# A change to a kernel

A Trainium2 kernel in raw Bass. Each change is traced through the code before it is run; then its result is given, and at the end why.

## The inputs

From the reference program:

~~~python
D_MODEL = 1024
BATCH = 1
SEQ = 512
DEPTH = 2
HEAD_DIM = 64
NSA_Q_HEADS = 6
NSA_KV_HEADS = 2
NSA_HPG = NSA_Q_HEADS // NSA_KV_HEADS
NSA_WIDTH = NSA_Q_HEADS * HEAD_DIM
N_BRANCH = 3
NSA_KV_COLS = N_BRANCH * 2 * NSA_KV_HEADS * HEAD_DIM
CMP_BLOCK = 32
CMP_STRIDE = 16
CMP_HIDDEN = 64
SEL_BLOCK = 64
SEL_TOP_N = 16
WINDOW = 512
FORCE_SCORE = 1.0e4
GLA_HEADS = 6
GLA_DK = 32
GLA_DV = 64
GLA_WIDTH = GLA_HEADS * GLA_DV
GLA_GATE_RANK = 16
GLA_GATE_NORM = 16.0
GLA_CHUNK = 64
POOL_WINDOWS = (2, 4, 8, 16)
POOL_GROUPS = 4
POOL_GROUP = 64
POOL_WIDTH = POOL_GROUPS * POOL_GROUP
MIX_WIDTH = NSA_WIDTH + GLA_WIDTH + POOL_WIDTH
SPLIT_SIZES = (NSA_WIDTH, NSA_KV_COLS, NSA_Q_HEADS * N_BRANCH,
               GLA_HEADS * GLA_DK, GLA_HEADS * GLA_DK, GLA_WIDTH, GLA_GATE_RANK, GLA_WIDTH,
               POOL_WIDTH)
P_IN = sum(SPLIT_SIZES)
D_FF = 4 * D_MODEL
ROPE_THETA = 500000.0
ROPE_DIM = HEAD_DIM // 4
Q_BLOCK = 128
SEL_Q_BLOCK = 32
LN_EPS = 1e-5
NA_QC = 16
def setup_inputs(seed=0):
    out = dict(first_inputs(seed))
    for name, value in second_inputs(seed + 1).items():
        if name != "x":
            out[name + "_2"] = value
    return out
def setup_inputs(seed=0):
    import zlib
    import numpy as np
    out = dict(_drawn_inputs(seed))
    spreads = {}
    factors = {'cmp_pos': 8.815,
     'gla_w_gate2': 2.931,
     'gla_b_gate': 8.0,
     'gla_norm_g': 22.282,
     'pool_scale': 25.904,
     'b_sink_2': 8.0}
    for name, (base, spread) in spreads.items():
        noise = np.random.default_rng([zlib.crc32(name.encode()), seed]).standard_normal(out[name].shape)
        drawn = base * np.exp(spread * noise) if base else spread * noise
        out[name] = __import__('jax').numpy.asarray(drawn.astype(out[name].dtype))
    for name, factor in factors.items():
        out[name] = (out[name] * factor).astype(out[name].dtype)
    return out
~~~

## The kernel

This version passes the check below. Parts that the changes do not touch are left out, as marked.

~~~python
from contextlib import ExitStack, contextmanager
import numpy as np
import concourse.bass as bass
from concourse import mybir
F32 = mybir.dt.float32
F32R = mybir.dt.float32r
ALU = mybir.AluOpType
ACT = mybir.ActivationFunctionType
AX = mybir.AxisListType
P = 128
S = 512
D = 1024
DC = D // P
QT = S // P
UNIT = 1024
DEPTH = 2
ALPHA = (2 * DEPTH) ** 0.25
# ... lines 18 to 24 left out
N_PROJ = 21
# ... lines 26 to 28 left out
V_LN = 0
V_RMS = 64
# ... lines 31 to 58 left out
    122: [("read_out", 1)], 123: [("read", 2)], 125: [("silu", 2)], 127: [("read_copy", 2)], 129: [("read_sq", 2)],
    132: [("read_norm", 2)], 135: [("read_out", 2)], 138: [("pools", 0)], 144: [("scores", 0)],
    147: [("values_in", 0)], 149: [("exps", (0, i)) for i in range(5)], 150: [("scores", 1)], 153: [("norm", 0)],
    155: [("values_in", 1)]}
# ... lines 63 to 70 stand in the diff
    return (0, 1, 4, 5, 7)[i] if i < 5 else (i + 1) % 2
def banks_embed(i):
    return (5, 0, 1, 4, 6, 5, 0, 1)[i]
EMB_BANKS = ((6, 7, 5, 0), (1, 4, 6, 7))
def together(width, lag=None):
# ... lines 76 to 78 left out
            order += [(t, k) for t in range(width)]
        if lag is not None and k >= lag:
            order.append((width, k - lag))
# ... lines 82 to 91 stand in the diff
    at, due = 0, []
    n = yield
    while True:
        out_ = []
        for _ in range(n):
            if at < n_tiles * 8 + 8 * part:
# ... lines 98 to 101 left out
                if at <= n_tiles * 8:
                    m, kc = order[at - 1] if at <= len(order) else divmod(at - 1, 8)
                    if kc == 7:
                        out_.append(("unit", m))
                        if turned(m):
                            due.append((m, at + (12 if at <= len(order) else 3)))
                else:
                    b = at - n_tiles * 8
                    if b % 8 == 0:
                        out_.append(("unit", n_tiles + b // 8 - 1))
# ... lines 112 to 117 left out
    at = moved = 0
# ... lines 119 to 125 left out
        for _ in range(n):
# ... lines 127 to 222 left out
class Count:
    def __init__(self, eng):
        self.eng, self.n, self.loops, self.homes = eng, {}, [], []
    def start(self, route):
        self.route, self.i = route, 0
        self.homes = []
    def peek(self):
        return self.route(self.i)
    def at(self, name, back=0, div=1, mult=1):
        v = (self.n.get(name, 0) // div - back) * mult
        for i, per in self.loops:
            k = per.get(name, 0) // div * mult
            if k:
                v = i * k + v
        return v
    def tick(self, name, k=1):
        self.n[name] = self.n.get(name, 0) + k
    def next_tile(self):
        self.b = b = self.peek()
        self.i += 1
        self.tick("tile")
        self.tick(f"used{b}")
        self.homes.append((b, self.n[f"used{b}"]))
        return b
    def skip_tiles(self, n):
        for _ in range(n):
            self.next_tile()
    def wait(self, sem, k=1):
        self.tick(sem.name, k)
        self.eng.wait_ge(sem, self.at(sem.name))
    @contextmanager
    def loop(self, rounds, **per):
        if rounds == 1:
            yield 0
            return
        start = dict(self.n)
        with self.eng.Fori(0, rounds) as i:
            self.loops.append((i, per))
            yield i
            self.loops.pop()
        did = {k: v - start.get(k, 0) for k, v in self.n.items() if v != start.get(k, 0)}
        assert did == per, f"one round adds {did}"
        for k, v in per.items():
            self.n[k] += v * (rounds - 1)
def build(nc, stream, x_t, p_t, small, vecs, tab1, tab_a, tab_b, consts, out):
    n_units = stream.shape[0]
    with ExitStack() as ctx:
        place = [16512]
        def at(name, shape, dt=F32, offset=None):
            size = int(np.prod(shape[1:])) * 4
            if offset is None:
                offset = place[0]
                place[0] += (size + 31) // 32 * 32
            return nc.alloc_sbuf_tensor_at(name, shape, dt, offset=offset)
        def sem(name):
            s = ctx.enter_context(nc.semaphore(name))
            return s
# ... lines 280 to 289 left out
        sq = [at(f"sq{i}", [P, S]) for i in range(2)]
        tmp = [at(f"tmp{i}", [P, S]) for i in range(2)]
        prod = [at(f"prod{i}", [P, S]) for i in range(2)]
        acc = at("acc", [P, S])
        rs = at("rs", [P, S])
        rs_in = at("rs_in", [P, S])
        ident = at("ident", [P, P])
        ones = at("ones", [P, P])
        vec = at("vec", [P, V_N])
        mix_at = place[0]
        mid = at("mid", [P, FF2C, 2, S], F32R)
# ... lines 301 to 361 left out
        bank = [ctx.enter_context(nc.psum_tensor(f"bank{i}", [P, S], F32)) for i in range(8)]
        raw_in = [sem(f"raw_in{i}") for i in range(4)]
        apart_in = sem("apart_in")
        hi_done = sem("hi_done")
        split_done = sem("split_done")
        unit_done = sem("unit_done")
        bank_free = [sem(f"bank_free{i}") for i in range(8)]
        relu_done = sem("relu_done")
        mid_hi, mid_ready = sem("mid_hi"), sem("mid_ready")
        sq_done, acc_done = sem("sq_done"), sem("acc_done")
# ... lines 372 to 377 stand in the diff
        part_made, h_ready = sem("part_made"), sem("h_ready")
        consts_in = sem("consts_in")
        h_in = [sem(f"h_in{i}") for i in range(4)]
# ... lines 381 to 440 left out
        def _(sp):
            c = Count(sp)
            for n in range(n_units):
# ... lines 444 to 448 left out
                if n >= 4:
                    held = max(u for u in range(n) if u not in APART and in_ring(u) == in_ring(n) - 4)
                    sp.wait_ge(unit_done, held + 1)
# ... lines 452 to 457 left out
        def _(pool):
            c = Count(pool)
            pool.dma_start(ident[:, :], consts[0]).then_inc(consts_in, 16)
            pool.dma_start(ones[:, :], consts[1]).then_inc(consts_in, 16)
# ... lines 462 to 465 left out
            def acc_read():
                k = c.n.get("stats", 0)
                if k:
                    pool.wait_ge(stat_done, k)
                c.tick("stats")
            def square_sums():
                acc_read()
                c.wait(pre_done)
                pool.memset(acc[:, :], 0.0).then_inc(acc_done, 1)
                c.wait(acc_done)
                for m in range(DC - 1):
                    c.wait(sq_done)
                    pool.tensor_tensor(acc[:, :], acc[:, :], sq[m % 2][:, :], ALU.add).then_inc(acc_done, 1)
                    c.wait(acc_done)
                c.tick("sq_done")
            def z_sums():
                acc_read()
                for m in range(DC - 1):
                    b = c.next_tile()
                    if m == 0:
                        pool.wait_ge(bank_free[b], c.at(f"used{b}"))
                    if m:
                        pool.wait_ge(bank_free[b], c.at(f"used{b}"))
                        pool.tensor_tensor(acc[:, :], h[:, 0, :] if m == 1 else acc[:, :], h[:, m, :],
# ... lines 490 to 495 stand in the diff
            def window_sums(k):
                a, b = acc[:, :], rs_in[:, :]
                src = proj[:, PU + k, :]
                cur, nxt, w, res = src, a, 1, {}
                for _ in range(2 + 2 * k):
                    pool.tensor_copy(nxt[:, 0:w], cur[:, 0:w])
                    link(pool.tensor_tensor(nxt[:, w:S], cur[:, w:S], cur[:, 0:S - w], ALU.add))
# ... lines 503 to 505 left out
                for e in range(2):
                    r = slice(e * HD, e * HD + HD)
                    ins = pool.tensor_tensor(win[r, :], res[(2, 4, 8, 16)[2 * k + e]][r, :],
                                             tb1[r, T_ICNT + k * S:T_ICNT + k * S + S], ALU.mult)
                link(ins)
                pool.tensor_tensor(src, win[:, :], src, ALU.subtract).then_inc(pooled, 1)
                c.wait(pooled)
            def first_mixers(order):
                c.start(banks_first)
                for stage, k in plan_n(order):
                    if stage == "unit" and k < N_PROJ:
                        b = c.next_tile()
                        if k in ROPED:
                            pool.wait_ge(bank_free[b], c.at(f"used{b}"))
# ... lines 520 to 523 left out
                            pool.tensor_tensor(ap, ap, rt, ALU.add).then_inc(rope_done, 1)
                        elif PU <= ORDER[k] < PU + 2:
                            pool.wait_ge(bank_free[b], c.at(f"used{b}"))
                            window_sums(ORDER[k] - PU)
                    elif stage == "part":
                        c.next_tile()
            def after(units_):
                pool.wait_ge(unit_done, units_)
            ffn, ple = 2 * FF2C + 3 * DC, 2 + DC
            u = 0
            for layer in range(DEPTH):
                if layer:
                    after(u)
                else:
                    pool.wait_ge(raw_in[1], 16)
                pool.dma_start(sm[:, SM_G2:], small[layer, :, SM_G2:]).then_inc(g2_in, 16)
                pool.dma_start(sm[:, 0:SM_G2], small[layer, :, 0:SM_G2]).then_inc(sm_in, 16)
                pool.dma_start(tb1[:, :], tab1).then_inc(tab_in, 16)
# ... lines 542 to 550 stand in the diff
                pool.wait_ge(bank_free[c.b], c.at(f"used{c.b}"))
                link(pool.tensor_tensor(rt, rt, sin, ALU.mult))
                pool.tensor_tensor(ap, ap, rt, ALU.add).then_inc(rotated, 1)
                c.tick("rope")
            def ropes_a():
                c.start(banks_mixer)
                for stage, k in plan_a():
                    if stage == "unit" and k < A_NEED:
                        c.next_tile()
                        if k % A_TILES < A_QK:
                            rope(aq[k // A_TILES % 2][:, k % A_TILES, :], tba[:, A_SIN:A_SIN + S])
                    elif stage == "part":
                        c.next_tile()
            def ropes_b():
                c.start(banks_mixer)
                for stage, k in plan_b():
                    if stage == "unit" and k < len(B_TILES):
                        c.next_tile()
# ... lines 569 to 572 left out
            for layer in range(DEPTH):
# ... lines 574 to 589 left out
                pool.wait_ge(sq_used, DC * (2 * DEPTH + 4 * layer + 3))
# ... lines 591 to 600 left out
        def _(pe):
# ... lines 602 to 607 left out
            def free_tile():
                b = c.next_tile()
                if c.n[f"used{b}"] > 1:
                    pe.wait_ge(bank_free[b], c.at(f"used{b}", back=1))
                return bank[b][:, :]
            def unit(dst, src, chunks, start, stop, ready=None):
                pe.wait_ge(split_done, c.at("unit") + 1)
                for j, kc in enumerate(chunks):
                    if ready is not None:
                        c.wait(ready)
                    mm = piece(dst, c.n.get("unit", 0), kc % 8 * P, src, kc, start and j == 0,
                               stop and j == len(chunks) - 1)
                mm.then_inc(unit_done, 1)
                c.tick("unit")
# ... lines 622 to 625 left out
            def tiles_of(n, src, spread=(range(8),), ready=None):
                for k in range(4):
                    tile(src, spread, *((ready,) if k == 0 else ()))
                with c.loop(n // 4 - 1, unit=4 * len(spread), **TILES4):
                    for k in range(4):
                        tile(src, spread)
            def first_tiles(order, summed=True, before=None):
                u, dst = c.n["unit"], {}
                for t, kc in order:
                    if t == 0:
                        if kc == 7 and summed:
                            pre_sum()
                        c.wait(x_ready)
                    if kc == 0:
                        if before is not None:
                            before(t)
                        dst[t] = free_tile()
                        pe.wait_ge(split_done, u + t + 1)
                    mm = piece(dst[t], u + t, kc * P, x, kc, kc == 0, kc == 7)
                    if kc == 7:
                        mm.then_inc(unit_done, 1)
                        c.tick("unit")
            def read_all():
                pe.wait_ge(bank_free[c.b], c.at(f"used{c.b}"))
                if c.n.get("pairs", 0):
                    pe.wait_ge(ot_ready, c.n["pairs"])
            def stat(added, n, last, made=None):
                c.wait(added, n)
                pe.matmul(bank[2][:, :], ones[:, :], acc[:, :], start=True, stop=False)
                if made is None:
                    read_all()
                else:
                    c.wait(made, DC)
                pe.matmul(bank[2][:, :], ones[:, :], last, start=False, stop=True).then_inc(stat_done, 1)
            def stat_z():
                stat(z_added, DC - 2, h[:, DC - 1, :])
            def stat_sq():
                stat(acc_done, DC, sq[1][:, :], sq_done)
            def stat_chunks():
                for k in range(DC):
                    c.wait(sq_made)
# ... lines 667 to 672 stand in the diff
                pe.matmul(bank[3][:, :], ones[:, :], acc[:, :], start=True, stop=True).then_inc(pre_done, 1)
            def turn(groups, banks=(4, 5)):
                for g in groups:
# ... lines 676 to 678 left out
                    for i, (dst, src) in enumerate(g):
# ... lines 680 to 682 left out
            def ds():
                for n in range(8):
                    t, half = n // 2, n % 2
                    r = slice(half * 64, half * 64 + 64)
                    for hh in range(6):
                        gi, q = hh // 4, hh % 4
                        mm = pe.matmul(bank[(2, 3, 6, 7)[half * 2 + gi]][q * 32:q * 32 + 32, n // 2 * HD:n // 2 * HD + HD],
# ... lines 690 to 713 left out
            def evicted(k):
                b, used = c.homes[k]
                if c.n[f"used{b}"] == used:
                    pe.wait_ge(bank_free[b], used)
# ... lines 718 to 813 left out
            def dense_n(layer, n, order):
# ... lines 815 to 832 left out
                if m < N_PROJ and j == 7 or m >= N_PROJ and n % 8 == 7:
                    mm.then_inc(unit_done, 1)
# ... lines 835 to 839 left out
            def rest_n(layer):
                for m in range(DC):
                    dst = free_tile()
                    for j in range(DC - N_PART):
                        kc, at_ = MIXED[N_PART + j], m * (DC - N_PART) + j
                        if at_ % 8 == 0:
                            pe.wait_ge(split_done, c.at("unit") + 1)
# ... lines 847 to 849 left out
                        if at_ % 8 == 7:
                            mm.then_inc(unit_done, 1)
# ... lines 852 to 855 left out
            for layer in range(DEPTH):
# ... lines 857 to 859 left out
                for stage, k in plan_n(order):
# ... lines 861 to 885 left out
                    elif stage == "read_norm":
# ... lines 887 to 889 left out
                        pe.matmul(bank[6][:, :], tb1[:, T_B64:T_B64 + P], sq[0][:, :], start=True, stop=True).then_inc(go_stat, 1)
# ... lines 891 to 902 left out
                    elif stage == "values":
                        values(layer, k)
                c.tick("pairs", 3)
# ... lines 906 to 925 stand in the diff
                for k in range(4):
                    tile(x)
                with c.loop(FF2C // 2 - 2, unit=4, **TILES4):
                    for k in range(4):
                        tile(x)
                tiles_of(8, mid, (range(0, 8), range(8, 16), range(16, FF2C)), ready=mid_ready)
            def dense(n, n_tiles, part, o, outs0):
                m, kc = BY_THREE[n] if n < len(BY_THREE) else divmod(n, 8)
# ... lines 934 to 939 left out
                if kc == 0:
                    free_tile()
# ... lines 942 to 950 left out
                if own and kc == 7 or not own and n % 8 == 7:
                    mm.then_inc(unit_done, 1)
# ... lines 953 to 955 left out
            def rest(part, n_chunks, o, outs0):
                for m in range(DC):
                    dst = free_tile()
                    for kc in range(part, n_chunks):
                        at_ = m * (n_chunks - part) + kc - part
                        if at_ % 8 == 0:
                            pe.wait_ge(split_done, c.at("unit") + 1)
# ... lines 963 to 965 left out
                    if at_ % 8 == 7:
                        mm.then_inc(unit_done, 1)
# ... lines 968 to 1078 left out
            for layer in range(DEPTH):
# ... lines 1080 to 1088 left out
                for n in range(2):
                    pe.wait_ge(split_done, c.n["unit"] + 1)
                    for j, b in enumerate(EMB_BANKS[n]):
                        pe.wait_ge(bank_free[b], c.n[f"used{b}"])
# ... lines 1093 to 1098 left out
                        else:
                            mm.then_inc(unit_done, 1)
# ... lines 1101 to 1104 left out
                first_tiles(GATED, before=lambda t: pe.wait_ge(emb_read, 8 * layer + 3 + t))
# ... lines 1106 to 1110 left out
        def _(act):
            c = Count(act)
            def split(k=1):
                for _ in range(k):
                    n = c.n.get("split", 0)
                    if n < n_units:
                        if n in APART:
                            c.wait(apart_in, 16)
                        else:
                            act.wait_ge(raw_in[in_ring(n) % 4], c.at("ring", back=-1, div=4, mult=16))
                            c.tick("ring")
                        act.activation(wh[n % 4][:, :], raw_of(n)[:, :], ACT.Copy).then_inc(hi_done, 1)
                        c.tick("split")
            def split_after(d, counts):
                split(counts[d] if d < len(counts) else 1)
# ... lines 1126 to 1128 left out
            def rstd(src, e, dst=rs):
                link(act.activation(dst[:, :], src, ACT.Ln, bias=eps[:, e:e + 1]))
                act.activation(dst[:, :], dst[:, :], ACT.Exp, scale=-0.5).then_inc(rstd_ready, 1)
            def square(k):
                n = c.n.get("sqm", 0)
                if n >= 2:
# ... lines 1135 to 1147 stand in the diff
                    if to_x:
                        act.activation(x[:, k, 0, :], prod[k % 2][:, :], ACT.Identity, bias=bias)
                        c.tick("affine")
# ... lines 1151 to 1156 stand in the diff
                square(k)
                if k == 1:
                    split()
            def unit_over():
                if c.n.get("begun", 0):
                    c.n["begun"] -= 1
# ... lines 1163 to 1171 stand in the diff
            def rms_pre(g, then=None):
                for k in range(DC):
                    pre_chunk(g, k, h_ready)
# ... lines 1175 to 1177 left out
            def rms_post():
                c.wait(stat_done)
                rstd(bank[2][:, :], 1)
            def tile_square(n):
                for k in range(n):
                    c.wait(unit_done)
                    if k < n - 1:
                        split()
                square_of(bank[c.next_tile()][:, :])
                split()
            def square_of(src):
                k = c.n.get("sqs", 0)
                act.wait_ge(acc_done, c.at("acc") + 1)
                act.activation(sq[k % 2][:, :], src, ACT.Square).then_inc(sq_done, 1)
# ... lines 1192 to 1207 left out
            for layer in range(DEPTH):
# ... lines 1209 to 1249 left out
                for stage, k in plan_n(BY_TWO if layer else []):
                    if stage == "unit":
                        c.wait(unit_done)
# ... lines 1253 to 1274 left out
                    elif stage == "read_sq":
                        c.wait(go_copied)
                        act.activation(sq[0][:, :], tmp[0][:, :], ACT.Square).then_inc(go_sq, 1)
# ... lines 1278 to 1301 left out
                        act.wait_ge(o_done, 12 * layer + 4 * k + 4)
                        act.activation(x[:, k, 0, :], bank[7][:, :], ACT.Copy).then_inc(ot_hi, 1)
                for k in range(DC - N_PART):
# ... lines 1305 to 1330 stand in the diff
                def two(i, counts=()):
                    for k in range(2):
                        unit_over()
                        b = c.next_tile()
                        split_after(2 * k, counts)
                        act.wait_ge(bank_free[b], c.at(f"used{b}"))
                        act.activation(tmp[k][:, :], tmp[k][:, :], ACT.Silu).then_inc(gate_made, 1)
                        c.wait(unit_done)
                        c.next_tile()
                        split_after(2 * k + 1, counts)
                        c.wait(pair_made)
                        act.activation(mid[:, i * 2 + k, 0, :], prod[k][:, :], ACT.Copy).then_inc(mid_hi, 1)
                c.start(banks_gated)
                two(0, AFTER_NORM)
                two(1)
                with c.loop(FF2C // 2 - 2, split=4, ring=4, unit_done=4, pair_made=2, **TILES4) as i:
# ... lines 1347 to 1356 left out
            def rest(n_units):
                for m in range(DC):
                    b = c.next_tile()
                    ended = (m + 1) * n_units % 8 == 0
                    if ended:
                        c.wait(unit_done)
                    act.wait_ge(bank_free[b], c.at(f"used{b}"))
# ... lines 1364 to 1436 left out
            for layer in range(DEPTH):
# ... lines 1438 to 1450 left out
                def emb_out(n, j):
                    if j < 3:
                        act.wait_ge(emb_made, 6 * layer + 3 * n + j + 1)
                    else:
                        c.wait(unit_done)
# ... lines 1456 to 1466 left out
                for k in range(DC):
# ... lines 1468 to 1470 left out
                    act.wait_ge(bank_free[b], c.at(f"used{b}"))
                    act.activation(tmp[k % 2][:, :], tmp[k % 2][:, :], ACT.Sigmoid).then_inc(gate_made, 1)
# ... lines 1473 to 1477 left out
                if layer < DEPTH - 1:
                    rms_pre(g + 64)
        @block.vector
        def _(dve):
            c = Count(dve)
            def split(k=1):
                for _ in range(k):
                    n = c.n.get("hi_done", 0)
                    if n < n_units:
                        c.wait(hi_done)
                        dve.tensor_tensor(low_of(n)[:, :], raw_of(n)[:, :], wh[n % 4][:, :].bitcast(F32),
                                          ALU.subtract).then_inc(split_done, 1)
            def split_after(d, counts):
                split(counts[d] if d < len(counts) else 1)
            def link(ins):
                ins.then_inc(dve_step, 1)
                c.wait(dve_step)
            def free(ins):
                ins.then_inc(bank_free[c.next_tile()], 1)
# ... lines 1497 to 1511 stand in the diff
                                             ALU.mult, ALU.mult).then_inc(normed, 1)
                scaled(0)
                scaled(1)
                for k in range(DC):
                    if k + 2 < DC:
# ... lines 1517 to 1526 stand in the diff
                                         x[:, k, 0, :].bitcast(F32), ALU.mult, ALU.subtract).then_inc(x_ready, 1)
                if k:
                    both = 2 if k == 1 else 1
                    c.wait(sq_made, both)
                    dve.tensor_tensor(acc[:, :], sq[0][:, :] if k == 1 else acc[:, :], sq[k % 2][:, :],
                                      ALU.add).then_inc(sq_used, both)
                    c.wait(sq_used, both)
                if k == 1:
                    split()
            def residual(g, pre=None, then=None):
                c.wait(rstd_ready)
                def part(k):
                    dve.scalar_tensor_tensor(prod[k % 2][:, :], y[:, k, :], vec[:, g + k:g + k + 1], rs[:, :],
                                             ALU.mult, ALU.mult).then_inc(part_made, 1)
                def add(k):
                    c.wait(part_made)
                    dve.tensor_tensor(h[:, k, :], h[:, k, :], prod[k % 2][:, :], ALU.add).then_inc(h_ready, 1)
                part(0)
                add(0)
# ... lines 1546 to 1557 left out
            def unit_over():
                if c.n.get("begun", 0):
                    c.n["begun"] -= 1
                else:
                    c.wait(unit_done)
            def begin():
                c.wait(unit_done)
                split()
                c.tick("begun")
                c.wait(rstd_ready)
# ... lines 1568 to 1570 left out
            def copy_tile_sq(dst, n):
                for k in range(n):
                    c.wait(unit_done)
# ... lines 1574 to 1583 left out
            def gate_sum(layer, i):
# ... lines 1585 to 1591 left out
                dve.tensor_tensor_scan(gt[0][0:w, i, :], tb1[0:w, T_RESET:T_RESET + S], tmp[i][0:w, :], 0.0,
                                       ALU.mult, ALU.add).then_inc(gk_done, 1)
            def settled():
                dve.wait_ge(bank_free[c.b], c.at(f"used{c.b}"))
            def decay(i):
# ... lines 1597 to 1605 left out
                dve.tensor_tensor(b3, last, b3, ALU.subtract).then_inc(gk_done, 1)
            def end(i):
                w, kc = ((128, GK), (64, GKX))[i]
                c.wait(gla_exp)
                ins = dve.tensor_tensor(proj[0:w, kc, :], proj[0:w, kc, :], gt[0][0:w, i, :], ALU.mult)
# ... lines 1611 to 1614 left out
            def states():
                link(dve.memset(st_gla[:, 0, :, :], 0.0))
                c.wait(ds_done)
                for n in range(7):
                    for gi, w in enumerate((128, 64)):
                        ins = dve.scalar_tensor_tensor(
# ... lines 1621 to 1625 left out
            def inside(t):
                c.wait(am_done)
                for hh in range(6):
                    ins = dve.scalar_tensor_tensor(
# ... lines 1630 to 1674 left out
            def read_copy():
                c.wait(go_done)
                dve.tensor_copy(tmp[0][0:64, :], bank[2][0:64, :])
                dve.tensor_copy(tmp[0][64:128, :], bank[3][64:128, :]).then_inc(go_copied, 1)
            def read_out(layer, cc):
# ... lines 1680 to 1684 left out
                dve.tensor_tensor(proj[:, GO + cc, :], tmp[1][:, :], prod[0][:, :], ALU.mult).then_inc(go_out, 1)
                c.wait(go_out)
            def scores(layer, s):
# ... lines 1688 to 1693 left out
                for b in range(2):
                    for g in range(2):
                        dve.tensor_tensor_reduce(
                            out=sc1[s % 2][:, g, b, 0:n], in0=bank[2 + 2 * b + g][:, 0:n], in1=caus, scale=1.0,
                            scalar=-3.0e38, op0=ALU.add, op1=ALU.max, accum_out=mx1[:, s % 3, g, b:b + 1]).then_inc(score_read, 1)
                        c.wait(score_read)
                dve.tensor_scalar(nm1[:, s % 3, :, :], mx1[:, s % 3, :, :], -0.125, None, ALU.mult).then_inc(max_ready, 1)
                if t == 0:
                    for g in range(2):
                        dve.tensor_tensor(scc[:, g, :], bank[4 + g][:, P:2 * P], tb1[:, T_CMP:T_CMP + P],
                                          ALU.add).then_inc(score_read, 1)
# ... lines 1705 to 1709 left out
                    dve.tensor_tensor(four, four, top, ALU.subtract).then_inc(cmax_ready, 1)
# ... lines 1711 to 1750 left out
            for layer in range(DEPTH):
                c.start(banks_first)
                for stage, k in plan_n(BY_TWO if layer else []):
                    if stage == "unit":
                        c.wait(unit_done)
# ... lines 1756 to 1809 left out
                    elif stage == "out_lo":
                        c.wait(ot_hi)
                        dve.tensor_tensor(x[:, k, 1, :], bank[7][:, :], x[:, k, 0, :].bitcast(F32),
                                          ALU.subtract).then_inc(ot_ready, 1)
                for m in range(DC):
                    blocks_ = range(m * (DC - N_PART), (m + 1) * (DC - N_PART))
                    ended = any(at_ % 8 == 7 for at_ in blocks_)
                    if ended:
                        c.wait(unit_done)
                    if blocks_[-1] % 8 != 7:
                        c.wait(part_done)
                    b = bank[c.peek()]
# ... lines 1822 to 1852 stand in the diff
                        scale_tile(tmp[k][:, :])
                        split_after(2 * k, counts)
                        scale_tile(prod[k][:, :])
                        split_after(2 * k + 1, counts)
                        dve.wait_ge(bank_free[c.b], c.at(f"used{c.b}"))
                        c.wait(gate_made)
                        dve.tensor_tensor(prod[k][:, :], tmp[k][:, :], prod[k][:, :], ALU.mult).then_inc(pair_made, 1)
                        c.wait(mid_hi)
                        lo_of(mid[:, i * 2 + k, 1, :], prod[k][:, :], mid[:, i * 2 + k, 0, :], mid_ready)
                c.start(banks_gated)
                two(0, AFTER_NORM)
                two(1)
                with c.loop(FF2C // 2 - 2, hi_done=4, unit_done=4, mid_hi=2, gate_made=2, **{"made mid_ready": 2}, **TILES4) as i:
# ... lines 1866 to 1870 left out
                with c.loop(2, hi_done=12, unit_done=12, sq_done=4, **TILES4) as i:
# ... lines 1872 to 1889 left out
            def rest(n_units):
                for m in range(DC):
                    if (m + 1) * n_units % 8:
                        c.wait(part_done)
                    else:
                        c.wait(unit_done)
# ... lines 1896 to 1899 left out
            def out_low(dst, src, hi, n):
                dve.wait_ge(o_hi, n + 1)
                dve.tensor_tensor(dst, src, hi.bitcast(F32), ALU.subtract).then_inc(o_lo, 1)
# ... lines 1903 to 2008 left out
            for layer in range(DEPTH):
# ... lines 2010 to 2020 left out
                def emb_splits(k):
                    if k in (2, 4):
                        c.wait(unit_done)
# ... lines 2024 to 2027 left out
                for k in range(DC):
# ... lines 2029 to 2032 left out
                    dve.tensor_tensor(y[:, k, :], tmp[k % 2][:, :], emb[:, k, :], ALU.mult).then_inc(sig_done, 1)
# ... lines 2034 to 2099 left out
        for half in range(2):
# ... lines 2101 to 2182 left out
~~~

## The check

Each version is built for the chip and then run in the instruction-level simulator with its race detector on. The run must end, and the outputs must be finite and agree with the reference within bounds. A version can fail by a data race, a semaphore race, a deadlock, NaN or inf, wrong values, a read of memory that it has not written, or a refusal by the build. The simulator fills memory that was never written with NaN and refuses most reads of bytes that still belong to an earlier tile.

## Change 1, to the kernel above

~~~diff
--- before.py
+++ after.py
@@ -63,8 +63,6 @@
 TILES4 = dict(tile=4, used0=1, used1=1, used4=1, used5=1)
 def banks_first(i):
     return (0, 1, 4)[i] if i < 3 else (i + 1) % 2
-def banks_up(i):
-    return (0, 1, 4, 5)[i % 4]
 def banks_gated(i):
     return (0, 1, 4, 5, 6, 0, 1, 4)[i] if i < 8 else (5, 0, 1, 4)[i % 4]
 def banks_mixer(i):
@@ -82,10 +80,10 @@
     return order
 BY_TWO, BY_THREE, GATED = together(2), together(3, 2), together(3, 4)
 AFTER_NORM, AFTER_EMBED = (0, 1, 0), (1, 1, 0, 1, 0)
-SECTIONS = [N_PROJ + DC + 8 * DC] * DEPTH
+SECTIONS = [N_PROJ + DC, 8 * DC] * DEPTH
 for mixer_units in (40, 20):
     SECTIONS += [2 * FF2C + 3 * DC, mixer_units, 2 * FF2C + 3 * DC, 2 + DC]
-APART = [sum(SECTIONS[:i]) + (6 if SECTIONS[i] == 2 + DC else 4) for i in range(DEPTH, len(SECTIONS))]
+APART = [sum(SECTIONS[:i]) + (6 if n == 2 + DC else 4) for i, n in enumerate(SECTIONS) if n != N_PROJ + DC]
 def in_ring(n):
     return n - sum(u < n for u in APART)
 def woven(n_tiles, part, turned, order):
@@ -372,6 +370,8 @@
         z_added = sem("z_added")
         gate_made, pair_made = sem("gate_made"), sem("pair_made")
         stat_done, pre_done = sem("stat_done"), sem("pre_done")
+        shift_made, shifted, moved_sq, spread_made = (
+            sem("shift_made"), sem("shifted"), sem("moved_sq"), sem("spread_made"))
         centred, sq_made, sq_used = sem("centred"), sem("sq_made"), sem("sq_used")
         rstd_ready, normed, affine = sem("rstd_ready"), sem("normed"), sem("affine")
         x_hi, x_ready = sem("x_hi"), sem("x_ready")
@@ -490,6 +490,30 @@
                                            ALU.add).then_inc(z_added, 1)
                         c.wait(z_added)
                 c.next_tile()
+            def moved_sums():
+                acc_read()
+                def add(m, first):
+                    pool.tensor_tensor(acc[:, :], h[:, 0, :] if first else acc[:, :], h[:, m, :], ALU.add).then_inc(z_added, 1)
+                    c.wait(z_added)
+                homes = [c.next_tile() for _ in range(DC)]
+                used = [u for _, u in c.homes[-DC:]]
+                for m in range(4):
+                    pool.wait_ge(bank_free[homes[m]], used[m])
+                    if m:
+                        add(m, m == 1)
+                c.wait(shift_made)
+                c.wait(shifted, DC)
+                for m in range(DC - 1):
+                    if m >= 5:
+                        pool.wait_ge(bank_free[homes[m]], used[m])
+                    c.wait(sq_made)
+                    if m:
+                        add(m, m == 1)
+                        pool.tensor_tensor(rs_in[:, :], sq[0][:, :] if m == 1 else rs_in[:, :], sq[m % 2][:, :],
+                                           ALU.add).then_inc(sq_used, 2 if m == 1 else 1)
+                        c.wait(sq_used, 2 if m == 1 else 1)
+                c.tick("sq_made")
+                c.tick("sq_used")
             def link(ins):
                 ins.then_inc(pool_step, 1)
                 c.wait(pool_step)
@@ -542,9 +566,11 @@
                 u += N_PROJ + DC + 8 * DC
                 first_mixers(BY_TWO if layer else [])
                 z_sums()
-                c.start(banks_up)
+                c.tick("sq_made", DC)
+                c.tick("sq_used", DC)
+                c.start(banks_gated)
                 c.skip_tiles(16 + DC + 16)
-                z_sums()
+                moved_sums()
             def rope(ap, sin):
                 k = c.n.get("rope", 0)
                 rt = prod[k % 2][:, :]
@@ -667,6 +693,25 @@
                     pe.matmul(bank[3][:, :], ones[:, :], sq[k % 2][:, :], start=k == 0,
                               stop=k == DC - 1).then_inc(sq_used, 1)
                 c.tick("sq_used", DC)
+            def last_tiles():
+                for m in range(DC):
+                    dst = free_tile()
+                    unit(dst, mid, range(0, 8), True, False, ready=mid_ready if m == 0 else None)
+                    if m == DC - 1:
+                        c.wait(shifted, DC)
+                        c.wait(z_added, DC - 2)
+                        pe.matmul(bank[2][:, :], ones[:, :], acc[:, :], start=True, stop=False)
+                        c.wait(sq_used, DC - 1)
+                        pe.matmul(bank[3][:, :], ones[:, :], rs_in[:, :], start=True, stop=False)
+                    unit(dst, mid, range(8, 16), False, True, ready=mid_ready if m == 0 else None)
+                    if m == 4:
+                        c.wait(z_added, 3)
+                        pe.matmul(bank[2][:, :], ones[:, :], acc[:, :], start=True, stop=True).then_inc(shift_made, 1)
+                read_all()
+                pe.matmul(bank[2][:, :], ones[:, :], h[:, DC - 1, :], start=False, stop=True).then_inc(stat_done, 1)
+                c.wait(sq_made, DC)
+                pe.matmul(bank[3][:, :], ones[:, :], sq[1][:, :], start=False, stop=True).then_inc(sq_used, 1)
+                c.tick("sq_used")
             def pre_sum():
                 c.tick("sq_made", DC)
                 c.wait(sq_used, DC)
@@ -906,20 +951,19 @@
                 rest_n(layer)
                 stat_z()
                 stat_chunks()
-                c.start(banks_up)
+                c.start(banks_gated)
                 for half in range(2):
                     if half == 0:
-                        first_tiles(BY_TWO, summed=False)
-                        for k in range(2):
+                        first_tiles(BY_THREE, summed=False)
+                        for k in range(4):
                             tile(x)
-                        with c.loop(3, unit=4, **TILES4):
+                        with c.loop(2, unit=4, **TILES4):
                             for k in range(4):
                                 tile(x)
+                        tiles_of(8, mid, (range(0, 8), range(8, 16)), ready=mid_ready)
                     else:
                         tiles_of(16, x)
-                    tiles_of(8, mid, (range(0, 8), range(8, 16)), ready=mid_ready)
-                stat_z()
-                stat_chunks()
+                        last_tiles()
             def ffn2():
                 c.start(banks_gated)
                 first_tiles(BY_THREE)
@@ -1135,13 +1179,21 @@
                     act.wait_ge(sq_used, n - 1)
                 act.activation(sq[k % 2][:, :], h[:, k, :], ACT.Square).then_inc(sq_made, 1)
                 c.tick("sqm")
-            def layer_norm(g, b, to_x, after=None):
+            def spread():
                 c.tick("stat_done")
                 for k in range(DC):
                     c.wait(centred)
                     square(k)
                 c.wait(sq_used, DC)
                 rstd(bank[3][:, :], 0)
+            def moved_spread():
+                c.wait(stat_done)
+                act.activation(tmp[0][:, :], bank[2][:, :], ACT.Square).then_inc(moved_sq, 1)
+                c.wait(spread_made)
+                rstd(rs[:, :], 0)
+                c.tick("sq_used", DC)
+                c.tick("centred", DC)
+            def layer_norm(g, b, to_x, after=None, wide=False):
                 for k in range(DC):
                     c.wait(normed)
                     bias = vec[:, b + k:b + k + 1]
@@ -1151,6 +1203,14 @@
                     act.activation(h[:, k, :], prod[k % 2][:, :], ACT.Identity, bias=bias).then_inc(affine, 1)
                     if after is not None:
                         after(k)
+                    if wide and k == 1:
+                        split()
+                if wide:
+                    begin()
+            def begin():
+                c.wait(unit_done)
+                split()
+                c.tick("begun")
             def pre_chunk(g, k, ready):
                 c.wait(ready)
                 act.activation(x[:, k, 0, :], h[:, k, :], ACT.Copy, scale=vec[:, g + k:g + k + 1]).then_inc(x_hi, 1)
@@ -1163,9 +1223,7 @@
                 else:
                     c.wait(unit_done)
             def pre_rstd():
-                c.wait(unit_done)
-                split()
-                c.tick("begun")
+                begin()
                 c.tick("sq_used", DC)
                 c.wait(pre_done)
                 rstd(bank[3][:, :], 1, rs_in)
@@ -1305,26 +1363,45 @@
                     c.wait(unit_done)
                     split()
                 c.skip_tiles(DC)
-                layer_norm(V_LN + 32 * layer, V_LN + 32 * layer + 8, True)
-                def up4(i):
+                spread()
+                layer_norm(V_LN + 32 * layer, V_LN + 32 * layer + 8, True, wide=True)
+                def up4(i, counts=()):
                     for k in range(4):
-                        c.wait(unit_done)
+                        unit_over()
                         b = c.next_tile()
                         act.activation(tmp[k % 2][:, :], bank[b][:, :], ACT.Relu).then_inc(relu_done, 1)
-                        split()
+                        split_after(k, counts)
                         act.wait_ge(bank_free[b], c.at(f"used{b}"))
                         act.activation(mid[:, i * 4 + k, 0, :], prod[k % 2][:, :], ACT.Copy).then_inc(mid_hi, 1)
-                c.start(banks_up)
-                for half in range(2):
-                    up4(0)
-                    with c.loop(3, split=4, ring=4, unit_done=4, **TILES4) as i:
-                        up4(i + 1)
-                    with c.loop(2, split=8, ring=8, unit_done=8, **TILES4):
-                        for k in range(4):
-                            for _ in range(2):
-                                c.wait(unit_done)
-                                split()
-                            c.next_tile()
+                c.start(banks_gated)
+                up4(0, AFTER_NORM)
+                up4(1)
+                with c.loop(2, split=4, ring=4, unit_done=4, **TILES4) as i:
+                    up4(i + 2)
+                with c.loop(2, split=8, ring=8, unit_done=8, **TILES4):
+                    for k in range(4):
+                        for _ in range(2):
+                            c.wait(unit_done)
+                            split()
+                        c.next_tile()
+                up4(0)
+                with c.loop(3, split=4, ring=4, unit_done=4, **TILES4) as i:
+                    up4(i + 1)
+                for m in range(DC):
+                    c.wait(unit_done)
+                    split()
+                    c.wait(unit_done)
+                    b = c.next_tile()
+                    if m >= 5:
+                        act.wait_ge(bank_free[b], c.at(f"used{b}"))
+                        square(m)
+                    split()
+                    if m == 4:
+                        for k in range(5):
+                            c.wait(shifted)
+                            square(k)
+                        c.tick("shifted", DC - 5)
+                moved_spread()
                 layer_norm(V_LN + 32 * layer + 16, V_LN + 32 * layer + 24, layer == 0,
                            None if layer == 0 else lambda k: pre_chunk(V_RMS, k, affine))
             def ffn2(embed=False):
@@ -1497,15 +1574,27 @@
             def lo_of(dst, src, hi, done):
                 dve.tensor_tensor(dst, src, hi.bitcast(F32), ALU.subtract).then_inc(done, 1)
                 c.tick(f"made {done.name}")
-            def layer_norm(g, to_x, after=None):
+            def layer_norm(g, to_x, after=None, wide=False, moved=False):
+                def centre(k):
+                    dve.tensor_tensor(h[:, k, :], h[:, k, :], bank[2][:, :], ALU.subtract).then_inc(centred, 1)
                 c.wait(stat_done)
-                for k in range(DC):
-                    dve.tensor_tensor(h[:, k, :], h[:, k, :], bank[2][:, :], ALU.subtract).then_inc(centred, 1)
-                c.wait(centred, DC)
+                if moved:
+                    c.wait(moved_sq)
+                for k in range(1 if moved else DC):
+                    centre(k)
+                if moved:
+                    c.wait(sq_used, DC)
+                    dve.tensor_tensor(rs[:, :], bank[3][:, :], tmp[0][:, :], ALU.subtract).then_inc(spread_made, 1)
+                    for k in range(1, 4):
+                        centre(k)
+                else:
+                    c.wait(centred, DC)
+                    c.tick("sq_used", DC)
                 c.tick("sq_made", DC)
-                c.tick("sq_used", DC)
                 c.wait(rstd_ready)
                 def scaled(k):
+                    if moved:
+                        c.wait(centred)
                     if k >= 2:
                         c.wait(affine)
                     dve.scalar_tensor_tensor(prod[k % 2][:, :], h[:, k, :], vec[:, g + k:g + k + 1], rs[:, :],
@@ -1517,10 +1606,18 @@
                         scaled(k + 2)
                     else:
                         c.wait(affine)
+                    if moved and k + 4 < DC:
+                        centre(k + 4)
                     if to_x:
                         lo_of(x[:, k, 1, :], h[:, k, :], x[:, k, 0, :], x_ready)
                     elif after is not None:
                         after(k)
+                    if wide and k == 1:
+                        split()
+                if wide:
+                    c.wait(unit_done)
+                    split()
+                    c.tick("begun")
             def low_part(g, k):
                 c.wait(x_hi)
                 dve.scalar_tensor_tensor(x[:, k, 1, :], h[:, k, :], vec[:, g + k:g + k + 1],
@@ -1822,31 +1919,49 @@
                     free(dve.tensor_tensor(h[:, m, :], h[:, m, :], b[:, :], ALU.add))
                     if ended:
                         split()
-                layer_norm(V_LN + 32 * layer, True)
-                def up4(i):
+                layer_norm(V_LN + 32 * layer, True, wide=True)
+                def up4(i, counts=()):
                     for k in range(4):
-                        c.wait(unit_done)
+                        unit_over()
                         c.wait(relu_done)
                         b = bank[c.peek()]
                         free(dve.tensor_tensor(prod[k % 2][:, :], tmp[k % 2][:, :], b[:, :], ALU.mult))
-                        split()
+                        split_after(k, counts)
                         c.wait(mid_hi)
                         lo_of(mid[:, i * 4 + k, 1, :], prod[k % 2][:, :], mid[:, i * 4 + k, 0, :], mid_ready)
-                c.start(banks_up)
-                for half in range(2):
-                    up4(0)
-                    with c.loop(3, hi_done=4, unit_done=4, relu_done=4, mid_hi=4, **{"made mid_ready": 4}, **TILES4) as i:
-                        up4(i + 1)
-                    with c.loop(2, hi_done=8, unit_done=8, **TILES4) as i:
-                        for k in range(4):
-                            c.wait(unit_done)
-                            split()
-                            c.wait(unit_done)
-                            b = bank[c.peek()]
-                            hm = h[:, i * 4 + k, :]
-                            free(dve.scalar_tensor_tensor(hm, hm, ALPHA if half == 0 else 1.0, b[:, :], ALU.mult, ALU.add))
-                            split()
-                layer_norm(V_LN + 32 * layer + 16, layer == 0, lambda k: low_part(V_RMS, k))
+                c.start(banks_gated)
+                UP = dict(hi_done=4, unit_done=4, relu_done=4, mid_hi=4, **{"made mid_ready": 4}, **TILES4)
+                up4(0, AFTER_NORM)
+                up4(1)
+                with c.loop(2, **UP) as i:
+                    up4(i + 2)
+                with c.loop(2, hi_done=8, unit_done=8, **TILES4) as i:
+                    for k in range(4):
+                        c.wait(unit_done)
+                        split()
+                        c.wait(unit_done)
+                        b = bank[c.peek()]
+                        hm = h[:, i * 4 + k, :]
+                        free(dve.scalar_tensor_tensor(hm, hm, ALPHA, b[:, :], ALU.mult, ALU.add))
+                        split()
+                up4(0)
+                with c.loop(3, **UP) as i:
+                    up4(i + 1)
+                for m in range(DC):
+                    c.wait(unit_done)
+                    split()
+                    c.wait(unit_done)
+                    b = bank[c.peek()]
+                    free(dve.tensor_tensor(h[:, m, :], h[:, m, :], b[:, :], ALU.add))
+                    split()
+                    if m == 4:
+                        c.wait(shift_made)
+                        settled()
+                        for k in range(DC):
+                            dve.scalar_tensor_tensor(h[:, k, :], bank[2][:, :], -2.0, h[:, k, :],
+                                                     ALU.mult, ALU.add).then_inc(shifted, 1)
+                        c.wait(shifted, DC)
+                layer_norm(V_LN + 32 * layer + 16, layer == 0, lambda k: low_part(V_RMS, k), moved=True)
             def ffn2(embed=False):
                 def two(i, counts=()):
                     for k in range(2):
~~~

### Trace

1. The diff, hunk by hunk.
- `banks_up` is removed, so these tiles now use `banks_gated`, which adds bank 6 at index 4.
- `SECTIONS` is split into 29 and 64 units. `APART` gains units 33 and 126.
- Four semaphores are added: `shift_made`, `shifted`, `moved_sq`, `spread_made`.
- Pool gets `moved_sums`, writing `acc` and `rs_in`, plus ticks and `skip_tiles` on `banks_gated`.
- PE gets `last_tiles`, using banks 2 and 3, and the FFN opens with `BY_THREE`.
- ACT gets `spread`, `moved_spread`, wide splits, and an unrolled last down projection with `square`.
- DVE gets `layer_norm(wide, moved)` and the shift of all `h` chunks by -2 × bank 2.

2. Tile routes. `banks_gated` gives 0,1,4,5,6,0,1,4 and then 5,0,1,4 repeating. PE: `first_tiles(BY_THREE)` is 4 tiles, then 4, then loop 2×4 = 16, then 8 mid tiles, 16 and 8, so 48. ACT and DVE: 8 unrolled, 8 looped, 8, 16, 8 = 48. Pool: 40 skipped plus 8 = 48. Every loop starts at index 8 or later on a multiple of 4, so each round uses 0,1,4,5 once, as `TILES4` asserts. `used6` rises by one per layer on all four engines. The last eight homes are 5,0,1,4,5,0,1,4.

3. Does bank 6 collide with a mixer reader? PE reaches tile 4 only after eight `x_ready` waits. DVE issues those after its mixer reads and after ACT's `affine`. That chain closes it.

4. Split balance. Before, the first four tiles caused four splits. Now there is one at k == 1, one in `begin`, then `AFTER_NORM` gives 0,1,0 and default 1: four again. `BY_THREE` starts its fourth tile at kc step 2, before unit U is done, so four units must be split. The initial lead is in lines left out. The RMS path already feeds `first_tiles(BY_THREE)` with the same k == 1 split, `begin` and `AFTER_NORM`. An `APART` unit at section start +4 fits a lead of 3: k == 1 splits U+3, whose `wh` slot held U-1, and `begin` splits U+4 after U is done. DVE mirrors both, with `begun` consumed by its `unit_over`.

5. `APART`. 29 + 4 = 33 and 93 + 29 + 4 = 126; the mixer sections of 29 are skipped. Later entries keep their positions, since 29 + 64 = 93. Both new units fall in unrolled code, and a loop of 4 or 8 ring units keeps `in_ring(n) % 4` periodic. The apart buffer's address is left out; nothing is concluded from it.

6. Loop assertions. DVE's `UP` counts four each of `hi_done`, `unit_done`, `relu_done`, `mid_hi`, `made mid_ready`. `up4` with no counts gives exactly that, `begun` being 0 by then. ACT's loops count `split`, `ring`, `unit_done` 4, or 8 for down tiles. They agree.

7. First phase of `last_tiles`. Pool waits for homes 0..3 and adds m = 1, 2, 3, so `z_added` is 3 and `acc` = h0+h1+h2+h3. PE at m = 4 waits for 3 and writes bank 2, then increments `shift_made`. DVE has freed tile 4, waits on `shift_made`, and `settled()` orders its write of h[4]. Could the shift overtake Pool's reads? No: `shift_made` follows `c.wait(z_added, 3)`. Could Pool rewrite `acc` under PE's matmul? Pool passes `c.wait(shift_made)` first.

8. Arithmetic. Layer norm subtracts bank 2 directly as the mean, so `ones` carries 1/1024. Four of eight chunks give half a mean, and -2 × it is a per-token constant on every chunk, including 5..7, which still await an addition. Layer norm is invariant under that. `(bank[2] * -2.0) + h` has one PSUM input and one SBUF input, legal for VectorE.

9. Second phase counts. `shifted` is 8 per layer: PE waits 8, Pool 8, DVE 8, ACT 5 plus a tick of 3. Pool takes `sq_made` 7 plus tick 1, adds m = 1..6 (six `z_added`), and gives `sq_used` 2+1+1+1+1+1 = 7. PE adds the eighth. `acc` holds h0..h6 and `rs_in` squares 0..6; PE adds h7 and `sq[1]`, which is square 7. The absolute `DC * (2 * DEPTH + ...)` wait still sees eight per norm.

10. Deadlock? ACT at m = 4 writes squares 0 and 1. Square 2 needs `sq_used` B+1, and Pool's m = 1 gives B+2. Squares 3 and 4 need Pool m = 2 and 3, which need only earlier squares. Square 5 needs tile 5 freed: PE has split units ahead, and DVE's pending split needs only ACT's first split of that m. PE at m = 7 waits for B+7, meaning square 6 and h[6], both from tile 6. Square 7 needs `sq_used` B+6, given at Pool m = 6, and tile 7 freed. No cycle.

11. PSUM. Bank 2 is restarted at m = 7 after `c.wait(shifted, DC)`, so DVE's reads have ended. Banks 2 and 3 hold separate groups and the tile's group is in another bank, so the clear by the first matmul, which the Trainium skill's page on PSUM limits to its own bank, harms none. ACT reads bank 2 for `moved_sq` after `stat_done`, and DVE reads it only after `c.wait(moved_sq)`. Bank 3 is read by DVE after the eighth `sq_used`, while ACT waits on `spread_made`.

12. The moved norm. Variance is bank 3 minus the squared residual mean, in `rs`; ACT's Ln then Exp run in place, linked. `tmp[0]` was last read by DVE in `up4`, before a `bank_free` that ACT waited for. Does `centre(0)` spoil a reader of h[0]? ACT's squares precede `moved_sq`; Pool's adds precede `stat_done`. `centre` runs 0, then 1..3, then k+4 at k = 0..3; `scaled(4)` at k = 2 follows `centre(4)` issued at k = 0, and each `scaled` waits one more `centred`. All eight are covered, and ACT ticks eight.

13. Reuse afterwards. `acc_read` waits on `stat_done`, which is behind PE's `acc` and `rs_in` matmuls. `sq` buffers are rewritten after `rstd`, itself behind the last `sq_used`. `mid_ready` is taken 16 times per half, at m == 0 only in the second half, matching `tiles_of`.

14. Weighing. No certain fault appears in the printed lines. The riskiest new access is the shift of `h` through bank 2, closed by `z_added` 3, `shift_made` and `shifted` 8. The remaining risk is the unseen apart buffer now loaded near the mixers. The forecast is a pass.

Verdict before the run: it passes the check (chance of passing: 84 in 100).

### Result

The version passed the check.

## Why change 1 passed

A near version failed with a data race:

~~~text
PsumBankConflict: PSUM bank conflict (core 0): DVE READ(bank2) and the earlier Activation READ(bank2) both use PSUM bank 2, partitions 0-31, and nothing orders them: the earlier instruction is Activation instruction #335 and engine DVE is only synchronized with Activation instructions through #334.
Prior Instruction I-15899 : ACT Activation wait:S[stat_done]>=2 out=[dt.float32@tmp0_68_set:[[512, 128], [1, 512]]] in=[dt.float32@bank2_set:[[512, 128], [1, 512]], 0, 1, 0] func=ActivationFunctionType.Square  update:S[moved_sq]++1
[cut]
~~~

From that version to this one:

~~~diff
--- before.py
+++ after.py
@@ -371,6 +371,6 @@
         gate_made, pair_made = sem("gate_made"), sem("pair_made")
         stat_done, pre_done = sem("stat_done"), sem("pre_done")
-        shift_made, shifted, moved_sq, spread_done, spread_made = (
-            sem("shift_made"), sem("shifted"), sem("moved_sq"), sem("spread_done"), sem("spread_made"))
+        shift_made, shifted, moved_sq, spread_made = (
+            sem("shift_made"), sem("shifted"), sem("moved_sq"), sem("spread_made"))
         centred, sq_made, sq_used = sem("centred"), sem("sq_made"), sem("sq_used")
         rstd_ready, normed, affine = sem("rstd_ready"), sem("normed"), sem("affine")
@@ -711,5 +711,5 @@
                 pe.matmul(bank[2][:, :], ones[:, :], h[:, DC - 1, :], start=False, stop=True).then_inc(stat_done, 1)
                 c.wait(sq_made, DC)
-                pe.matmul(bank[3][:, :], ones[:, :], sq[1][:, :], start=False, stop=True).then_inc(spread_done, 1)
+                pe.matmul(bank[3][:, :], ones[:, :], sq[1][:, :], start=False, stop=True).then_inc(sq_used, 1)
                 c.tick("sq_used")
             def pre_sum():
@@ -1579,16 +1579,17 @@
                     dve.tensor_tensor(h[:, k, :], h[:, k, :], bank[2][:, :], ALU.subtract).then_inc(centred, 1)
                 c.wait(stat_done)
-                for k in range(2 if moved else DC):
+                if moved:
+                    c.wait(moved_sq)
+                for k in range(1 if moved else DC):
                     centre(k)
                 if moved:
-                    c.wait(moved_sq)
-                    c.wait(spread_done)
+                    c.wait(sq_used, DC)
                     dve.tensor_tensor(rs[:, :], bank[3][:, :], tmp[0][:, :], ALU.subtract).then_inc(spread_made, 1)
-                    centre(2)
-                    centre(3)
+                    for k in range(1, 4):
+                        centre(k)
                 else:
                     c.wait(centred, DC)
+                    c.tick("sq_used", DC)
                 c.tick("sq_made", DC)
-                c.tick("sq_used", DC)
                 c.wait(rstd_ready)
                 def scaled(k):
~~~

The easiest place to break is bank 2 after PE's last `stat_done`. ACT reads it for `act.activation(tmp[0][:, :], bank[2][:, :], ACT.Square)`, and DVE reads the same bank in `centre`. Both start from `stat_done`, so that semaphore orders neither against the other. The deciding rule comes from the message and the PSUM skill page: two engines may not touch one bank × quadrant at once, reads against reads included.

In this version `if moved: c.wait(moved_sq)` stands before the first `centre(k)`, so every DVE read follows ACT's completed read. The near version ran `for k in range(2 if moved else DC): centre(k)` first and waited on `moved_sq` only afterwards. Its message names exactly that pair: ACT's Square waiting for `stat_done` and updating `moved_sq`, then a DVE read of bank 2, with DVE synchronized only through #334 and the Square being #335.

Bank 3 is kept by `c.wait(sq_used, DC)`: Pool gives 2+1+1+1+1+1 = 7 and PE the eighth. The near version sent PE's increment to `spread_done` while still ticking `sq_used`. By the printed lines that leaves 7 increments against 8 counted, so a later wait would likely fall short; not run.

On a chip. No chip run of this version is shown, and a pass in the simulator leaves that open.

The trace in hindsight. The forecast was right. Step 11 decided it, with "DVE reads it only after `c.wait(moved_sq)`", though step 14 ranked the shift through bank 2 as riskier.

Step 10 is false twice. "Squares 3 and 4 need Pool m = 2 and 3": they need B+2 and B+3, given at m = 1 and m = 2. "`sq_used` B+6, given at Pool m = 6": the counts after m = 1..6 are B+2 to B+7, so m = 5 gives B+6. Its finding of no cycle stands.

The split lead in step 4 rested on left-out lines and analogy, and step 5 left the apart buffer open. The pass settles both for the simulator.

To carry over. When a change lets two engines read one PSUM bank after the same semaphore, check that one engine also waits for the other's completed read. When a last increment moves to another semaphore, recount the increments against every tick of the old one.
